# A change to a kernel

A Trainium2 kernel in raw Bass. Each change is traced through the code before it is run; then its result is given, and at the end why.

## The inputs

From the reference program:

~~~python
D_MODEL = 1024
BATCH = 1
SEQ = 512
DEPTH = 1
DEC_BATCH = 1
DEC_SEQ = 32
PAST_LEN = 128
CHUNK = 64
Q_BLOCK = 128
H_A = 8
DH_A = 64
WA = H_A * DH_A
H_B = 8
DK_B = 64
DV_B = 128
QK_B = H_B * DK_B
V_B = H_B * DV_B
CONV_W = 4
CONV_DIM = 2 * QK_B + V_B
N_GROUPS = 4
EXPERTS_PER_GROUP = 8
N_EXPERTS = N_GROUPS * EXPERTS_PER_GROUP
TOP_K = 2
D_EXPERT = 512
MOE_BLOCK = 128
EPS = 1e-6
IN_SPLITS = (WA, WA, WA, H_A, QK_B, QK_B, V_B, H_B, H_B, V_B, D_MODEL, D_MODEL)
D_IN = 3 * WA + H_A + 2 * QK_B + V_B + 2 * H_B + V_B + 2 * D_MODEL
kernel_name = "fox_gdn_hier_moe_streaming_step"
_drawn_inputs = setup_inputs
def setup_inputs(seed: int = 0) -> dict:
    key = jax.random.key(seed)
    ks = jax.random.split(key, 32)
    f32 = jnp.float32
    L = DEPTH
    def nrm(k, shape, scale):
        return jax.random.normal(k, shape, f32) * scale
    def gain(k, shape):
        return 1.0 + 0.05 * jax.random.normal(k, shape, f32)
    dt = jnp.exp(jax.random.uniform(ks[13], (L, H_B), f32, math.log(0.001), math.log(0.1)))
    return {
        "x_prompt": nrm(ks[0], (BATCH, SEQ, D_MODEL), 1.0),
        "x_sample": nrm(ks[1], (DEC_BATCH, DEC_SEQ, D_MODEL), 1.0),
        "cache_fox_k": nrm(ks[2], (L, DEC_BATCH, PAST_LEN, H_A, DH_A), 1.0),
        "cache_fox_v": nrm(ks[3], (L, DEC_BATCH, PAST_LEN, H_A, DH_A), 1.0),
        "cache_fox_logf": jax.nn.log_sigmoid(1.0 + jax.random.normal(ks[4], (L, DEC_BATCH, PAST_LEN, H_A), f32)),
        "state_gdn": nrm(ks[5], (L, DEC_BATCH, H_B, DK_B, DV_B), 0.1),
        "state_gdn_conv": nrm(ks[6], (L, DEC_BATCH, CONV_W - 1, CONV_DIM), 1.0),
        "g_mix": gain(ks[7], (L, D_MODEL)),
        "w_in": nrm(ks[8], (L, D_MODEL, D_IN), D_MODEL ** -0.5),
        "b_f": 1.0 + 0.1 * jax.random.normal(ks[9], (L, H_A), f32),
        "g_qnorm": gain(ks[10], (L, DH_A)),
        "g_knorm": gain(ks[11], (L, DH_A)),
        "w_conv": nrm(ks[12], (L, CONV_W, CONV_DIM), CONV_W ** -0.5),
        "a_log": jnp.log(jax.random.uniform(ks[14], (L, H_B), f32, 1.0, 16.0)),
        "dt_bias": dt + jnp.log(-jnp.expm1(-dt)),
        "g_onorm": gain(ks[15], (L, DV_B)),
        "b_gate": nrm(ks[16], (L, 2 * D_MODEL), 0.1),
        "w_br_a": nrm(ks[17], (L, WA, D_MODEL), WA ** -0.5),
        "w_br_b": nrm(ks[18], (L, V_B, D_MODEL), V_B ** -0.5),
        "w_out": nrm(ks[19], (L, D_MODEL, D_MODEL), D_MODEL ** -0.5),
        "g_ffn": gain(ks[20], (L, D_MODEL)),
        "w_grp": nrm(ks[21], (L, D_MODEL, N_GROUPS), D_MODEL ** -0.5),
        "b_grp": nrm(ks[22], (L, N_GROUPS), 0.01),
        "w_exp": nrm(ks[23], (L, D_MODEL, N_EXPERTS), D_MODEL ** -0.5),
        "b_exp": nrm(ks[24], (L, N_EXPERTS), 0.01),
        "w_e1": nrm(ks[25], (L, N_EXPERTS, D_MODEL, D_EXPERT), D_MODEL ** -0.5),
        "w_e3": nrm(ks[26], (L, N_EXPERTS, D_MODEL, D_EXPERT), D_MODEL ** -0.5),
        "w_e2": nrm(ks[27], (L, N_EXPERTS, D_EXPERT, D_MODEL), D_EXPERT ** -0.5),
    }
def setup_inputs(seed=0):
    import zlib
    import numpy as np
    out = dict(_drawn_inputs(seed))
    spreads = {}
    factors = {'b_grp': 2.777, 'b_exp': 4.275}
    for name, (base, spread) in spreads.items():
        noise = np.random.default_rng([zlib.crc32(name.encode()), seed]).standard_normal(out[name].shape)
        drawn = base * np.exp(spread * noise) if base else spread * noise
        out[name] = __import__('jax').numpy.asarray(drawn.astype(out[name].dtype))
    for name, factor in factors.items():
        out[name] = (out[name] * factor).astype(out[name].dtype)
    return out
~~~

## The kernel

This version passes the check below. Parts that the changes do not touch are left out, as marked.

~~~python
from contextlib import ExitStack
import concourse.bass as bass
from concourse import mybir
DT = mybir.dt
F32, F32R, I32, U32 = DT.float32, DT.float32r, DT.int32, DT.uint32
ALU = mybir.AluOpType
ACT = mybir.ActivationFunctionType
AX = mybir.AxisListType
D = 1024
KD = D // 128
NS, NP = 32, 512
NT = NS + NP
HALF = NT // 2
TILES = [(0, NS)] + [(NS + 128 * i, 128) for i in range(NP // 128)]
H, DH = 8, 64
DV = 128
PAST = 128
# ... lines 18 to 20 left out
NCC = CONV_CH // 128
# ... lines 22 to 32 left out
PAIR = 32 + H
LOW_HEADS = 4
C_FQ, C_FK, C_FV = 0, WA, 2 * WA
C_LOGF = 3 * WA
C_CONV = C_LOGF + H
# ... lines 38 to 42 left out
FOX0 = 1 + NCC
GATE_B = [37, 38, 39, 40, 45, 47, 49, 51]
BRANCH_B = [41, 42, 43, 44, 46, 48, 50, 52]
GA0 = 53
EARLY_PARTS = [(BRANCH_B[0], h, d) for h in range(2) for d in range(LOW_HEADS)]
class Marks:
    def __init__(self, sem, names):
        self.sem, self.at, self.made = sem, {n: i + 1 for i, n in enumerate(names)}, 0
# ... lines 51 to 57 left out
    def __init__(self, eng, sem, start=0):
        self.eng, self.sem, self.n = eng, sem, start
# ... lines 60 to 68 left out
    def sb(self, name, shape, dt=F32, ctx=None, high=False):
        size = 4
        for n in shape[1:]:
            size *= n
        size = -(-size // 32) * 32
        low, top = -(-self.nc.sbuf_base // 32) * 32, self.nc.sbuf_top // 32 * 32
        at = top - size if high else low
        for a, b in sorted(self.live, reverse=high):
            if (at >= b) if high else (at + size <= a):
                break
            at = min(at, a - size) if high else max(at, b)
        assert low <= at <= top - size, (name, size, sorted(self.live))
        span = (at, at + size)
        self.live.append(span)
        (ctx or self.top).callback(self.live.remove, span)
        self.at[name] = at
        return self.nc.alloc_sbuf_tensor_at(name, shape, dt, offset=at)
# ... lines 86 to 95 left out
    def sem(self, name, ctx=None):
        s = self.nc.alloc_semaphore(name=name)
        if ctx is None:
            self.stage_sems.append(s)
        return s
# ... lines 101 to 114 left out
def build(nc, ins, outs):
    k = Kernel(nc, ins, outs)
    k.chains = {}
    with k.top:
# ... lines 119 to 123 left out
        k.bank = [k.top.enter_context(nc.psum_tensor(f"bank{b}", [128, 512], F32)) for b in range(8)]
        k.table = nc.dram_tensor("token_rows", [NT, D], F32).ap()
        k.ytok = nc.dram_tensor("choice_rows", [4 * NT, D // 2], F32).ap()
# ... lines 127 to 133 left out
        with ExitStack() as mixer:
            k.mixer = mixer
            k.ident, k.ones, k.striu = (k.sb(name, [128, 128]) for name in ("ident", "ones", "striu"))
            k.eps, k.one = (k.sb(name, [128, 1]) for name in ("eps", "one"))
            mixer_tensors(k)
            conv_ctx = mixer.enter_context(ExitStack())
            k.conv_ctx = conv_ctx
            k.fox_ctx, k.triu_ctx = mixer.enter_context(ExitStack()), mixer.enter_context(ExitStack())
            with ExitStack() as k.stream_ctx:
                small = [(0, w_in_cols(k, C_LOGF, H)), (32, w_in_cols(k, C_BETA, H)), (64, w_in_cols(k, C_DECAY, H))]
                columns = [C_CONV + 128 * c for c in range(NCC)] + [C_FQ + 128 * c for c in range(12)] + \
# ... lines 145 to 171 left out
                k.ms = k.over("mix_sample", [128, 2, KD, NS], F32R, "late", 4 * 2 * KD * NP)
# ... lines 173 to 178 left out
def start(k):
    nc, i = k.nc, k.i
    k.head_ones = k.sb("head_ones", [128, 128], F32, k.mixer)
# ... lines 182 to 188 stand in the diff
    k.gk = k.sb("gk", [128, 1], F32, k.mixer)
    k.go = k.sb("go", [128, 1], F32, k.mixer)
    k.bgate = k.sb("bgate", [128, 16], F32, k.mixer)
    k.lastT = k.sb("conv_lastT", [96, 128], F32, k.mixer)
# ... lines 193 to 200 stand in the diff
    xn = k.sb("nt_xn", [128, 2, D], F32, k.stage)
    g_mix = k.sb("g_mix_rows", [128, D], F32, k.stage)
    junk, rt, rr = k.junk, stat[:, 1], stat[:, 2]
    filled, ints, done, early = (k.sem("const_" + n) for n in ("filled", "ints", "done", "early"))
# ... lines 205 to 212 left out
    with nc.Block() as block:
        @block.vector
        def _(v):
# ... lines 216 to 218 left out
            nc.vector.memset(k.striu[:], 1.0).then_inc(early, 1)
# ... lines 220 to 242 left out
            for t, (c0, n) in enumerate(TILES):
                if t + 2 < 5:
                    normalise(t + 2)
                for b in range(2):
                    v.wait_ge(hi_done, 2 * t + b + 1)
                    nc.vector.tensor_tensor(k.xlo[:, 4 * b:4 * b + 4, c0:c0 + n],
                                            k.bank[4 + 2 * (t % 2) + b][:, 0:4 * n].rearrange("p (k n) -> p k n", k=4),
                                            k.xhi[:, 4 * b:4 * b + 4, c0:c0 + n].bitcast(F32),
                                            ALU.subtract).then_inc(lo_done, 1)
        @block.gpsimd
        def _(g):
            g.wait_ge(early, 1)
# ... lines 255 to 278 left out
        def _(sp):
            for t, (c0, n) in enumerate(TILES):
                src = i["x_sample"][0] if t == 0 else i["x_prompt"][0, 128 * (t - 1):128 * t, :]
                sp.dma_start(x[0:n, t, :], src).then_inc(x_loaded[t], 16)
                if t == 0:
                    sp.dma_start(g_mix[:], i["g_mix"].broadcast_to([128, D])).then_inc(gain, 16)
# ... lines 285 to 289 left out
            with nc.allow_non_contiguous_dma(reason="small parameters"):
# ... lines 291 to 303 left out
                for dst, src in loads:
                    sp.dma_start(dst, src).then_inc(k.small_in, 16)
                k.small_loads = 16 * len(loads)
        @block.scalar
        def _(a):
            c = k.chain(a, "scalar")
            a.wait_ge(early, 1)
            def squares(t):
# ... lines 312 to 314 left out
                nc.scalar.activation(rt[0:n, t:t + 1], stat[0:n, 0, t:t + 1], ACT.Sqrt, bias=k.eps[0:n, :],
                                     scale=1.0 / D).then_inc(rms, 1)
            def high(t):
                c0, n = TILES[t]
                a.wait_ge(moved, t + 1)
                for b in range(2):
                    nc.scalar.activation(k.xhi[:, 4 * b:4 * b + 4, c0:c0 + n],
                                         k.bank[4 + 2 * (t % 2) + b][:, 0:4 * n].rearrange("p (k n) -> p k n", k=4),
                                         ACT.Copy).then_inc(hi_done, 1)
# ... lines 324 to 357 left out
class Stream:
# ... lines 359 to 367 left out
        self.bank = bank or (lambda c, h: k.bank[2 * (c % 2) + h])
# ... lines 369 to 374 left out
        before = sum(1 for j in range(c) if self.emptier[j] == self.emptier[c])
        eng.wait_ge(self.emptied_of(c), 2 * before + h + 1)
    def load(self, sp, c):
# ... lines 378 to 380 left out
        for dst0, src in srcs:
            w = src.shape[-1]
            sp.dma_start(self.raw[:, c % RAWS, 0:nk, dst0:dst0 + w], src).then_inc(self.loaded[c % RAWS], 16)
# ... lines 384 to 403 left out
    def part(self, pe, c, h, d):
        nk = self.chunks[c][1]
        xhi, xlo = self.k.rows[self.chunks[c][2]]
        if d == 0:
            pe.wait_ge(self.lo, c + 1)
            if self.behind(c) >= 0:
                self.wait_emptied(pe, self.behind(c), h)
        cols = slice(h * HALF, (h + 1) * HALF)
        whi, wlo = self.whi[:, c % OPS, d, :], self.wlo[:, c % RAWS, d, :]
        for n, (w, x) in enumerate(((whi, xhi), (whi, xlo), (wlo, xhi))):
            last = self.k.nc.tensor.matmul(self.bank(c, h)[:, 0:HALF], w, x[:, d, cols],
                                           start=(d == 0 and n == 0), stop=(d == nk - 1 and n == 2))
        if d == nk - 1:
            last.then_inc(self.half, 1)
    def product(self, pe, c):
        for h in range(2):
            for d in range(self.chunks[c][1]):
                self.part(pe, c, h, d)
class Fill:
    def __init__(self, stream, chunks, points, done=()):
# ... lines 424 to 427 left out
        self.parts, at = {}, 0
# ... lines 429 to 431 left out
    def halves(self, name):
        return [(c, h) for c, h, d in self.parts[name] if d == self.nk(c) - 1]
    def splits(self, name):
        return [c + LEAD for c, h in self.halves(name) if h == 0 and c + LEAD < self.n]
# ... lines 436 to 439 left out
def convolved_projections(k):
    nc = k.nc
    ctx = k.conv_ctx
# ... lines 443 to 452 stand in the diff
        k.sT = k.sb("small_cols", [96, NT], F32, ctx)
        tmp = k.sb("small_tmp", [96, 2, NT], F32, ctx)
        cin = k.sb("conv_in", [128, 2, 3 + NS + 3 + NP], F32, ctx)
        acc = k.sb("conv_acc", [128, 2, 3 + NS + NP], F32, ctx)
        last3 = k.last3
        W = 3 + NS + NP
        s = k.first_stream
        summed = k.sem("cv_summed")
# ... lines 461 to 467 stand in the diff
                      [k.bank[4:6], k.bank[6:8]])
        group_at = {6: (0, 1), 8: (2, 3), 10: (4, 5), 12: (6, 7)}
# ... lines 470 to 473 left out
        with nc.Block() as block:
# ... lines 475 to 495 left out
            def _(pe):
                for d in range(KD):
                    s.part(pe, 0, 1, d)
                for c in range(NCC):
# ... lines 500 to 509 left out
                    if c == 15:
# ... lines 511 to 517 left out
                        nc.tensor.matmul(k.bank[4][:, 40:72], k.ones[:], later, start=True, stop=True)
                        for t in range(1, 5):
                            last = nc.tensor.matmul(k.bank[5][0:H, 128 * (t - 1):128 * t], g[:, t, :], k.triu[:, 0:128],
# ... lines 521 to 528 stand in the diff
                for j in range(1, LEAD):
                    s.split_hi(a, j)
                a.wait_ge(k.small_in, k.small_loads)
                c_(nc.scalar.activation(k.sm_coef[64:72, :], k.sm_coef[64:72, :], ACT.Exp))
                c_(nc.scalar.activation(k.sm_coef[64:72, :], k.sm_coef[64:72, :], ACT.Copy, scale=-1.0))
                c_(nc.scalar.activation(k.gq[:], k.gq[:], ACT.Copy, scale=DH ** -0.5))
                s.split_hi(a, LEAD)
                for c in range(NCC):
# ... lines 537 to 545 left out
                    nc.scalar.activation(cin[:, c % 2, 6 + HALF:6 + NT], s.bank(c + 1, 1)[:, 0:HALF], ACT.Copy)\
# ... lines 547 to 551 left out
                    if c == 1:
                        s.wait_emptied(a, 0, 1)
                        c_(nc.scalar.activation(tmp[:, 0, :], k.sT[:], ACT.Abs))
# ... lines 555 to 560 stand in the diff
                    a.wait_ge(s.half, 2 * FOX0 + h + 1)
                    nc.scalar.activation(k.fT[:, 0, h * HALF:(h + 1) * HALF], s.bank(FOX0, h)[:, 0:HALF], ACT.Copy)\
                        .then_inc(s.emptied_of(FOX0), 1)
                    s.ahead(a, FOX0, h)
            @block.vector
            def _(v):
                c_ = k.chain(v, "vector")
                for dst, src in ((k.identr, k.ident), (k.selr, k.sel), (k.selpr, k.selpair)):
# ... lines 569 to 575 stand in the diff
                    c_(nc.vector.tensor_scalar(k.sT[:, h * HALF:(h + 1) * HALF], s.bank(0, h)[0:96, 0:HALF],
                                               k.sm_bias[0:96, :], k.sm_sign[0:96, :], ALU.add, ALU.mult))
                for b in range(2):
# ... lines 579 to 581 left out
                for c in range(NCC):
                    if c == 3:
                        v.wait_ge(logged, 1)
                        c_(nc.vector.scalar_tensor_tensor(out=tmp[:, 1, :], in0=k.sT[:], scalar=0.0, in1=tmp[:, 0, :],
# ... lines 586 to 596 left out
                    c_(nc.vector.tensor_scalar(ac[:, 0:W], ci[:, 0:W], k.wconv[:, 0, c:c + 1], None, ALU.mult))
                    for w in range(1, CONV_W):
# ... lines 599 to 601 left out
                        if w < CONV_W - 1:
                            c_(op)
                        else:
                            op.then_inc(summed, 1)
                    nc.vector.tensor_copy(last3[:, 0:3, c], ci[:, NS:NS + 3])
# ... lines 607 to 626 stand in the diff
        self.nsq, self.nrt, self.npairs = sq.shape[1], rt.shape[1], len(pairs)
        self.squared, self.summed, self.logged, self.rooted, self.scaled = (
            k.sem(f"{name}_{n}") for n in ("squared", "summed", "logged", "rooted", "scaled"))
# ... lines 630 to 650 left out
    def roots(self, a, group):
# ... lines 652 to 660 left out
        for j in group:
            a.wait_ge(self.logged, j + 1)
            act(self.rt[:, j % self.nrt, :], self.rt[:, j % self.nrt, :], ACT.Exp, scale=-0.5).then_inc(self.rooted, 1)
    def logs(self, a, j):
# ... lines 665 to 667 left out
        for h in range(2):
            last = self.k.nc.scalar.activation(self.rt[:, j % self.nrt, h * HALF:(h + 1) * HALF],
                                               self.pairs[j % self.npairs][h][:, 0:HALF], ACT.Ln, bias=self.k.eps[:],
                                               scale=self.items[j][4])
        last.then_inc(self.logged, 1)
    def exps(self, a, first, n):
        a.wait_ge(self.logged, first + n)
        rt = self.rt[:, first % self.nrt:first % self.nrt + n, :]
        self.k.nc.scalar.activation(rt, rt, ACT.Exp, scale=-0.5).then_inc(self.rooted, n)
    def scale(self, v, group):
# ... lines 678 to 682 left out
def delta_net(k):
# ... lines 684 to 686 left out
    NCH = NP // 128
    heads = lambda r, a: [2 * p + a for p in P4] if r == 0 else [2 * (r - 1) + a] * 4
    tiles = lambda r: [0] * 4 if r == 0 else [1, 2, 3, 4]
# ... lines 690 to 696 stand in the diff
        points.update({f"low{t}": 4, f"join{t}": 4, f"cross{t}": 4, f"last{t}": 4, f"inner{t}": 5, f"new{t}": 4, f"state{t}": 5})
    s_ = k.first_stream
    c0_ = NCC + 1
    fill = Fill(s_, range(c0_, c0_ + 20), points)
    G, nG, Gt, kf, GTs = k.G, k.nG, k.Gt, k.kf, k.GTs
    with ExitStack() as ctx:
        sb = lambda name, shape, dt=F32: k.sb("g_" + name, shape, dt, ctx)
# ... lines 704 to 709 left out
        S, Sg = sb("states", [128, 2, 4, DV]), sb("state_grown", [128, 4, DV])
# ... lines 711 to 728 left out
        sem = lambda name: k.sem("g_" + name)
        grown, loaded = sem("factors"), sem("state_loaded")
# ... lines 731 to 737 left out
        GROW = [0, 4, 1, 2, 3]
        egs, egx, qd = mark("egsum", GROW), mark("egexp", GROW), mark("qd", GROW)
# ... lines 740 to 756 left out
        before, after = lambda t: S[:, (t + 1) % 2], lambda t: S[:, t % 2]
# ... lines 758 to 761 left out
        parts = [(slice(0, NS), slice(0, 1)), (slice(0, 128), slice(1, 5))]
        norms = Norms(k, "hn", [(k.fT, c, (k.gq if c < 4 else k.gk)[:], k.head_ones, 1.0 / DH,
                                 lambda g, c=c: s_.wait_emptied(g, c0_ + c, 1)) for c in range(8)], sq, rt, [B[3:5]])
        with nc.Block() as block:
# ... lines 766 to 839 left out
            def _(pe):
                def deal(name):
                    for c, h, d in fill.parts[name]:
                        s_.part(pe, c, h, d)
                nc.tensor.transpose(B[5][0:96, 0:128], k.last3[:].rearrange("p a c -> p (a c)"), k.ident[:, :])\
                    .then_inc(last_turned, 1)
                def score(r):
# ... lines 847 to 855 left out
                    for a in A:
# ... lines 857 to 861 left out
                        if r == 0:
                            for u in P4:
                                last = nc.tensor.matmul(bank[:, u * w:u * w + w], k.selr[:, 2 * u + a, :], GTs[:, 0:NS],
                                                        start=False, stop=(u == 3))
                        else:
# ... lines 867 to 872 stand in the diff
                            at_m.wait(pe, (r - 1, a))
                    for u in P4:
# ... lines 875 to 880 left out
                deal("begin")
# ... lines 882 to 884 left out
                def keys(t):
# ... lines 886 to 1074 left out
            def _(v):
# ... lines 1076 to 1079 left out
                v.wait_ge(grown, 1)
                for a in A:
                    last = V_.tensor_copy(eglp[rows(a)], egl[rows(a), :, a::2])
                last.then_inc(grown, 1)
# ... lines 1084 to 1159 left out
                        grow_keys(t + 1)
                    next_state(t)
            @block.scalar
# ... lines 1163 to 1169 stand in the diff
                            s.wait_ge(staged[i % 2], 16 * (i // 2))
                        dst = k.fT[:, c - c0_, f] if i < 0 else stage[:, i % 2, f]
                        act(dst, s_.bank(c, h)[:, 0:HALF], ACT.Copy if i < 4 else ACT.Silu).then_inc(s_.emptied_of(c), 1)
                        s_.ahead(s, c, h)
                        if h == 1 and i >= 0:
                            s_.wait_emptied(s, c, 1)
                            s.dma_start(k.vz[i], stage[:, i % 2, :]).then_inc(staged[i % 2], 16)
                for rw, ts_ in parts:
                    act(beta[rw, ts_], k.smt[rw, ts_, 32:40], ACT.Exp)
                for rw, ts_ in parts:
                    act(eG[rw, ts_], G[rw, ts_], ACT.Exp)
                    act(kf[rw, ts_], kf[rw, ts_], ACT.Exp)
                act(egl[:], Gt[:], ACT.Exp).then_inc(grown, 1)
                keep("early")
                keep("begin")
                for r in R:
                    w = width(r)
                    for a in A:
                        decayed.wait(s, (r, a))
                        if r >= 1:
                            at_m.wait(s, (r - 1, a))
                        for u in P4:
# ... lines 1192 to 1197 stand in the diff
                    f = slice(0, 4 * width(r))
                    egs.wait(s, r)
                    if i >= 2:
                        qd.wait(s, GROW[i - 2])
                    egx.mark(act(egp[:, i % 2, f], B[4 if r == 0 else r - 1][:, f], ACT.Exp), r)
                keep("keys")
                grow(0)
                keep("egs")
# ... lines 1206 to 1280 left out
            def _(g):
                gp = nc.gpsimd
                own = Chain(g, sem("own_pool"))
                def split(name):
                    for c in fill.splits(name):
                        s_.split_lo(g, c)
                        g.wait_ge(s_.lo, c + 1)
                own(gp.memset(Y[:], 0.0))
                own(gp.memset(Ys, 0.0))
                for n, y_ in enumerate((Ys, Y[:])):
                    g.affine_select(out=y_, in_=y_, compare_op=ALU.not_equal, fill=1.0, base=0, pattern=[[1, 32], [-1, 32]],
                                    channel_multiplier=0).then_inc(unit, 1)
                    g.wait_ge(unit, n + 1)
                gp.memset(Xs[:], 0.0).then_inc(zeroed, 1)
                gp.memset(Xt[:], 0.0).then_inc(zeroed, 1)
# ... lines 1296 to 1301 stand in the diff
                    if j in split_at:
                        split(split_at[j])
                    m = 32 - j
                    outer = tmps[:, 0:j * m].rearrange("q (i n) -> q i n", i=j)
                    own(gp.tensor_tensor(outer, Us[:, 0:j, j].unsqueeze(2).broadcast_to([H, j, m]),
                                         Ys[:, j, j:32].unsqueeze(1).broadcast_to([H, j, m]), ALU.mult))
                    last = gp.tensor_tensor(Ys[:, 0:j, j:32], Ys[:, 0:j, j:32], outer, ALU.subtract)
                    if j > 1:
                        own(last)
                last.then_inc(s_solved, 1)
# ... lines 1312 to 1318 stand in the diff
                        kq.wait(g, (4, 1))
                        q, e = k.cqk[:, 0:4, 0:NS], egp[:, i % 2, 0:4 * NS].rearrange("p (u n) -> p u n", u=4)
# ... lines 1321 to 1323 left out
                def grow_state(t):
                    g.wait_ge(grown, 2)
                    if t == 0:
                        g.wait_ge(loaded, 32)
# ... lines 1328 to 1335 stand in the diff
                    split(name)
                for t in chunks:
                    for name in ("low", "join", "cross", "last", "inner"):
                        split(f"{name}{t}")
                    if t >= 2:
                        grow_state(t)
                    if t <= 2:
                        vsum.wait(g, t)
                        x = t % 2
                        own(gp.memset(Xt[0:32, x, :, 32:64], 0.0))
                        own(gp.memset(Xt[64:96, x, :, 96:128], 0.0))
                        cleared.mark(gp.memset(Xs[32:64, x, :, 0:32], 0.0), t + 2)
                        cleared.wait(g, t + 2)
                    split(f"new{t}")
                    split(f"state{t}")
def attention(k):
# ... lines 1352 to 1358 stand in the diff
    k.yah = k.sb("ya_hi", [128, 4, NT], F32R, k.mixer, high=True)
    k.yal = k.sb("ya_lo", [128, 4, NT], F32R, k.mixer, high=True)
    k.rows["ya"] = (k.yah, k.yal)
    k.part = k.sb("part", [128, KD, NT], F32, k.mixer, high=True)
    k.run(fox_heads)
    k.fox_ctx.close()
def keep_gate(k, a, c, h, dst, col):
    s = k.first_stream
    a.wait_ge(s.half, 2 * c + h + 1)
    k.nc.scalar.activation(dst[:, h * HALF:(h + 1) * HALF], s.bank(c, h)[:, 0:HALF], ACT.Tanh, bias=k.bgate[:, col:col + 1],
                           scale=0.5).then_inc(s.emptied_of(c), 1)
def head_rows(k):
    nc, ctx = k.nc, k.stage
    s_, fT, vt, kTs = k.first_stream, k.fT, k.vt, k.kTs
    sb = lambda name, shape: k.sb("f1_" + name, shape, F32, ctx)
# ... lines 1374 to 1378 left out
    points = {"s": 2}
    points.update({f"n{h}": 1 for h in range(6)})
    points.update({"x1": 8, "t1": 16, "t3": 8, "t4": 8})
    fill = Fill(s_, GATE_B[1:4], points)
# ... lines 1383 to 1387 left out
    SK = PAST + NS
    with nc.Block() as block:
        @block.sync
        def _(sp):
# ... lines 1392 to 1397 left out
            for t, (c0, n) in enumerate(TILES):
                for what, src, sem, gone in (("k", kt[0:n, t % 2, :], kc, k_out[t % 2]), ("v", vt[0:n, t, :], vc, v_out)):
# ... lines 1400 to 1402 left out
                    sp.dma_start(dst, src).then_inc(gone, 16)
# ... lines 1404 to 1416 left out
        def _(pe):
            def deal(name):
                for c, h, d in fill.parts[name]:
                    s_.part(pe, c, h, d)
# ... lines 1421 to 1461 left out
        def _(v):
            def gated(h):
                norms.scale(v, (h,))
# ... lines 1465 to 1467 left out
            def keep_keys(t):
                n = TILES[t][1]
                v.wait_ge(tk, t + 1)
                if t >= 2:
# ... lines 1472 to 1478 stand in the diff
            v.wait_ge(rest, 1)
            for f, src in ((slice(0, SK), k.bank[6][0:H, 0:SK]), (slice(SK, SK + NP), bk[0][0:H, :])):
                own(nc.vector.tensor_scalar(k.ncs[0:H, f], src, -1.0, None, ALU.mult))
                last = nc.vector.scalar_tensor_tensor(out=k.ncs[32:PAIR, f], in0=src, scalar=-1.0,
                                                      in1=k.ncs[0:H, f].bitcast(F32), op0=ALU.mult, op1=ALU.subtract)
            last.then_inc(restc, 1)
            def low_part(h):
                v.wait_ge(hi, h + 1)
                nc.vector.tensor_tensor(k.ybl[:, h, :], k.yb[:, h, :], k.ybh[:, h, :].bitcast(F32), ALU.subtract).then_inc(low, 1)
# ... lines 1488 to 1503 left out
        def _(a):
# ... lines 1505 to 1507 left out
            def keep(name):
                for c, h in fill.halves(name):
                    keep_chunk(c, h)
            def keep_values(t):
                n = TILES[t][1]
                a.wait_ge(tv, t + 1)
                nc.scalar.activation(vt[0:n, t, :], bv[t % 2][0:n, :], ACT.Copy).then_inc(vc, 1)
            def high(h):
                a.wait_ge(gate, h + 1)
                nc.scalar.activation(k.ybh[:, h, :], k.yb[:, h, :], ACT.Copy).then_inc(hi, 1)
# ... lines 1518 to 1542 left out
def fox_heads(k):
# ... lines 1544 to 1547 left out
    J = len(items)
    SK = PAST + NS
# ... lines 1550 to 1554 left out
    fill = Fill(s_, range(BRANCH_B[0], BRANCH_B[7] + 1), even(12 * 2 * KD - len(EARLY_PARTS), [f"{x}{j}" for j in range(J + 2) for x in "ab"]),
                EARLY_PARTS)
    sb = lambda name, shape, dt=F32: k.sb("f_" + name, shape, dt, ctx)
# ... lines 1558 to 1564 left out
    S, T, O, Z = k.bank[2:4], k.bank[4:6], k.bank[6], k.bank[7]
    sides = [(a, f) for a in A for f in (slice(0, SK), slice(SK, NK))]
    with nc.Block() as block:
        @block.gpsimd
        def _(g):
            def mask(j):
# ... lines 1571 to 1576 left out
                own = ncb[0:n, p % 2, :, m0:m0 + n]
                nc.gpsimd.tensor_tensor(own, own, k.causal_neg[0:n, 0:n].unsqueeze(1).broadcast_to([n, 2, n]), ALU.add)\
                    .then_inc(masked, 1)
            def low_part(h):
                nc.gpsimd.tensor_tensor(k.ybl[:, h, :], k.yb[:, h, :], k.ybh[:, h, :].bitcast(F32), ALU.subtract).then_inc(low_heads, 1)
# ... lines 1582 to 1592 left out
        def _(pe):
            def deal(name):
                for c, h, d in fill.parts[name]:
                    if c == BRANCH_B[0] and h == 0 and d >= LOW_HEADS:
                        pe.wait_ge(low_heads, d - LOW_HEADS + 1)
                    s_.part(pe, c, h, d)
            def spread(p, i):
# ... lines 1600 to 1603 left out
                nc.tensor.matmul(Z[:, 0:n], k.selr[:, 2 * p + a, :], k.ncs[:, f], start=True, stop=True).then_inc(bias, 1)
            def scores(j):
# ... lines 1606 to 1610 left out
                for a in A:
                    b = slice(64 * a, 64 * a + 64)
                    keys = kTs[b, p, :] if t == 0 else fT[b, 4 + p, NS:NS + nk]
# ... lines 1614 to 1652 left out
        def _(v):
            own = k.chain(v, "vector")
# ... lines 1655 to 1679 left out
            def scale(j):
# ... lines 1681 to 1688 left out
            def low(j):
# ... lines 1690 to 1692 left out
                nc.vector.tensor_tensor(k.yal[:, p, c0:c0 + n], O[:, 0:n],
                                        k.yah[:, p, c0:c0 + n].bitcast(F32), ALU.subtract).then_inc(outl, 1)
# ... lines 1695 to 1704 left out
        def _(a):
            def keep(name):
                for c, h in fill.halves(name):
                    if c in GATE_B:
                        b = GATE_B.index(c)
                        if h == 0:
                            s_.wait_emptied(a, BRANCH_B[b - 4], 1)
                        keep_gate(k, a, c, h, k.sgb[:, b % 4, :], 8 + b)
                    s_.ahead(a, c, h)
            def spread(p, i):
# ... lines 1715 to 1718 left out
                nc.scalar.activation(ncb[:, p % 2, x, f], Z[:, 0:f.stop - f.start], ACT.Copy).then_inc(biasc, 1)
# ... lines 1720 to 1741 left out
            def high(j):
# ... lines 1743 to 1745 left out
                nc.scalar.activation(k.yah[:, p, c0:c0 + n], O[:, 0:n], ACT.Copy).then_inc(outh, 1)
# ... lines 1747 to 1759 left out
def mixed_rows(k):
    nc, ctx = k.nc, k.stage
    s_, mp, ms, part = k.first_stream, k.mp, k.ms, k.part
# ... lines 1763 to 1766 left out
    with nc.Block() as block:
# ... lines 1768 to 1794 left out
        def _(a):
            for c in range(KD):
# ... lines 1797 to 1808 left out
                nc.scalar.activation(ms[:, 0, c, :], tmp[:, c % 2, 0:NS], ACT.Copy, scale=0.5).then_inc(high, 1)
# ... lines 1810 to 1812 left out
        def _(v):
            for c in range(KD):
# ... lines 1815 to 1825 left out
                nc.vector.tensor_tensor(tmp[:, c % 2, :], tmp[:, c % 2, :], part[:, c, :], ALU.add).then_inc(gated, 1)
# ... lines 1827 to 1829 left out
                nc.vector.scalar_tensor_tensor(out=ms[:, 1, c, :], in0=tmp[:, c % 2, 0:NS], scalar=0.5,
                                               in1=ms[:, 0, c, :].bitcast(F32), op0=ALU.mult, op1=ALU.subtract).then_inc(low, 1)
class OutStream:
# ... lines 1833 to 1843 left out
    def load(self, sp, j):
        if j >= KD:
            sp.wait_ge(self.used, j - KD + 1)
        src = self.k.i["w_out"][0, 128 * (j % KD):128 * (j % KD) + 128, 512 * (j // KD):512 * (j // KD) + 512]
        sp.dma_start(self.raw[:, j % KD, :], src).then_inc(self.loaded[j % KD], 16)
    def split_hi(self, a, j):
# ... lines 1850 to 1852 left out
        self.k.nc.scalar.activation(self.whi[:, j % KD, :], self.raw[:, j % KD, :], ACT.Copy).then_inc(self.hi, 1)
    def split_lo(self, g, j):
        g.wait_ge(self.hi, self.turn[j] + 1)
        self.k.nc.gpsimd.tensor_tensor(self.wlo[:, j % KD, :], self.raw[:, j % KD, :], self.whi[:, j % KD, :].bitcast(F32),
                                       ALU.subtract).then_inc(self.lo, 1)
# ... lines 1858 to 1868 left out
    def second_half(self, pe, bank, t, first, chunks=range(KD)):
# ... lines 1870 to 1877 left out
def expert_tensors(k):
    nc, ctx = k.nc, k.experts
    sem = lambda name: k.sem(name, ctx)
# ... lines 1881 to 1893 left out
    k.halves = k.table.rearrange("t (two n) -> (t two) n", two=2)
# ... lines 1895 to 1901 left out
    keep = lambda name, *dims: k.sb("c_" + name, [128] + list(dims), F32, ctx)
# ... lines 1903 to 1916 left out
    k.early = lambda name, *dims, dt=F32: k.within("c_" + name, [128] + list(dims), dt, "e_w3_3", size)
    k.wr, k.br, k.gcol = k.early("w_router", KD, NL), k.early("b_router", NL), k.early("g_ffn_cols", KD)
def load_router(k, sp):
    with k.nc.allow_non_contiguous_dma(reason="router columns"):
        for dst, src in ((k.wr[:, :, 0:GROUPS], k.i["w_grp"][0].rearrange("(k p) n -> p k n", p=128)),
# ... lines 1922 to 1926 left out
            sp.dma_start(dst, src).then_inc(k.router_loaded, 16)
def expert_matrix(k, name, e):
    src = k.i[name]
    return src[0, e] if isinstance(e, int) else src[0, bass.ds(e, 1)].rearrange("o r n -> (o r) n")
def load_weights(k, sp, name, tiles, loaded, e, slot):
    src = expert_matrix(k, name, e).rearrange("(p k) n -> p (k n)", p=128)
    sp.dma_start(tiles[slot][:].rearrange("p k n -> p (k n)"), src).then_inc(loaded[slot], 16)
# ... lines 1934 to 1936 left out
def load_half(k, sp, name, tile, part, e, loaded):
    src = expert_matrix(k, name, e).rearrange("(p k) n -> p (k n)", p=128)
    half = slice(2048 * part, 2048 * part + 2048)
    sp.dma_start(tile[:].rearrange("p k n -> p (k n)")[:, half], src[:, half]).then_inc(loaded, 16)
def load_down_half(k, sp, e, slot, part, loaded):
    src = expert_matrix(k, "w_e2", e).rearrange("(a p b) n -> p a (b n)", a=2, p=128)
    sp.dma_start(k.w2[slot][:].rearrange("p (a b) n -> p a (b n)", a=2)[:, part], src[:, part]).then_inc(loaded, 16)
def load_down(k, sp, e, slot):
    src = expert_matrix(k, "w_e2", e).rearrange("(a p b) n -> p a (b n)", a=2, p=128)
    sp.dma_start(k.w2[slot][:].rearrange("p (a b) n -> p a (b n)", a=2), src).then_inc(k.w2_loaded[slot], 16)
def project_and_choose(k):
# ... lines 1948 to 1953 left out
    both, run, tmp = T("both", 3, NE), T("run", 2, NE), T("tmp", NE)
    r1, b1 = [T(f"rank_oh{j}", 2 * SLOTS) for j in range(2)], T("blk_oh", 2, NE)
    made, padded, zeroed, based, weighed, added0, added1, squared, rms, turned, moved, scored, biased, chosen, \
        counted, ranked, listed, projected, columns, inverted, k.picked, k.normed = (k.sem("c_" + n) for n in (
# ... lines 1958 to 1963 left out
    P, TA, TB, L, C, S = k.bank[0:2], k.bank[2], k.bank[3], k.bank[4:6], k.bank[6], k.bank[7]
# ... lines 1965 to 1985 left out
    def on_gpsimd(g):
# ... lines 1987 to 1993 left out
        g.iota(token_i[:, 0:1], pattern=[[0, 1]], base=2 * NP - 2 * NT, channel_multiplier=2).then_inc(made, 1)
# ... lines 1995 to 2001 left out
    def on_scalar(a):
# ... lines 2003 to 2018 left out
        for s in range(1, RING):
            nc.scalar.activation(k.xg[:, s, :], k.striu[:, 0:1].broadcast_to([128, D // 2]), ACT.Copy).then_inc(k.cleared, 1)
        a.wait_ge(based, 1)
        for i, t, c0, n in tiles:
# ... lines 2023 to 2026 left out
            nc.scalar.activation(rt[0:n, t:t + 1], s1[0:n, t:t + 1], ACT.Sqrt, bias=s0[0:n, t:t + 1],
                                 scale=1.0 / D).then_inc(rms, 1)
# ... lines 2029 to 2033 left out
            if i < 4:
                nc.scalar.activation(xn[i % 2][0:n, :].rearrange("n (k p) -> n p k", k=KD), rows, ACT.Copy,
                                     scale=rr[0:n, t:t + 1]).then_inc(k.normed, 1)
# ... lines 2037 to 2044 left out
    def on_tensor(pe):
# ... lines 2046 to 2066 left out
        def count(i, n):
# ... lines 2068 to 2071 left out
            nc.tensor.matmul(C[0:n, 0:NE], k.striu[0:n, 0:n], both[0:n, slot(i), :], start=(i == 0), stop=True).then_inc(counted, 1)
# ... lines 2073 to 2079 left out
        def first_rows(i):
            t, n = tiles[i][1], tiles[i][3]
            pe.wait_ge(columns, i + 1)
# ... lines 2083 to 2116 left out
    def on_vector(v):
# ... lines 2118 to 2137 left out
        V.tensor_tensor(k.wr[:], k.wr[:], k.gcol[:].unsqueeze(2).broadcast_to([128, KD, NL]), ALU.mult).then_inc(weighed, 1)
        v.wait_ge(squared, 5)
        V.tensor_scalar(s0[:], s0[:], 1.0 / D, EPS, ALU.mult, ALU.add).then_inc(based, 1)
        def ranks(i):
# ... lines 2142 to 2157 left out
            V.scalar_tensor_tensor(out=k.first_oh[0:n, t, :], in0=r1[0][0:n, 0:SLOTS], scalar=scaled[0:n, :], in1=other[0:n, :],
                                   op0=ALU.mult, op1=ALU.add).then_inc(columns, 1)
# ... lines 2160 to 2206 left out
def expert_blocks(k):
# ... lines 2208 to 2232 left out
    nothing = k.over("b_nothing", [128, D // 2], F32, "c_xn", 2 * D)
# ... lines 2234 to 2248 left out
    S, M, X = k.bank[7], k.bank[6], (k.bank[0], k.bank[5])
# ... lines 2250 to 2286 left out
    def products(pe, b, u, nu, d2, nd, half, m, own=False, ahead=None, halves=False):
# ... lines 2288 to 2291 left out
        for bank, w, loaded, made in ((1, k.w1, k.w1_loaded, first), (2, k.w3, k.w3_loaded, up)):
# ... lines 2293 to 2322 left out
    def scalar_part(a, b, u, nu, d2, nd, half, m, own=False, ahead=None, halves=False):
# ... lines 2324 to 2328 left out
        nc.scalar.activation(y[:], k.bank[4][:], ACT.Copy).then_inc(out, 1)
    def columns(v, b, a):
# ... lines 2331 to 2334 left out
        nc.vector.tensor_tensor(xT[:, f], X[a][:, 0:4 * SLOTS].rearrange("p (k s) -> p k s", k=4),
                                k.gain[:, f].unsqueeze(2).broadcast_to([128, 4, SLOTS]), ALU.mult).then_inc(copied, 1)
    def vector_part(v, b, u, nu, d2, nd, half, m, own=False, ahead=None, halves=False):
# ... lines 2338 to 2362 left out
    def run_blocks(eng, part, beside=lambda s: None):
# ... lines 2364 to 2384 left out
    whole = k.ytok.rearrange("(m two) n -> m (two n)", two=2)
    def load_rows(eng):
        eng.wait_ge(all_in, 1)
        for m, t in enumerate(ORDER):
            for j in range(2):
                c0, rows = NT * j + ROW0[t], TILES[t][1]
                eng.dma_start(yrows[0:rows, t, j, :], whole[c0:c0 + rows, :]).then_inc(k.got[2 * m + j], 16)
# ... lines 2392 to 2472 left out
    def on_tensor(pe):
# ... lines 2474 to 2494 left out
        def own(m, t, alone):
            rows = TILES[t][1]
            for a in range(2):
                last = nc.tensor.matmul(END[m][a][0:rows, :], last_rows[sl[a], t, 0:rows], y[sl[a], :], start=True, stop=alone)
            return last
# ... lines 2500 to 2513 left out
    def on_scalar(a):
# ... lines 2515 to 2518 left out
        def beside(b):
            if b == NE - 2:
                a.wait_ge(last_turned, 1)
                nc.scalar.activation(last_rows[:, 1:5, :], k.bank[6][:].rearrange("p (t n) -> p t n", t=4), ACT.Copy)
                nc.scalar.activation(last_rows[:, 0, 0:NS], k.bank[7][:, 0:NS], ACT.Copy).then_inc(last_kept, 1)
# ... lines 2524 to 2528 left out
    def on_vector(v):
# ... lines 2530 to 2610 left out
        V.tensor_tensor(e2[:], k.em8[:, :, 1], k.em8[:, :, 0], ALU.subtract).then_inc(diffs, 1)
# ... lines 2612 to 2690 left out
~~~

## The check

Each version is built for the chip and then run in the instruction-level simulator with its race detector on. The run must end, and the outputs must be finite and agree with the reference within bounds. A version can fail by a data race, a semaphore race, a deadlock, NaN or inf, wrong values, a read of memory that it has not written, or a refusal by the build. The simulator fills memory that was never written with NaN and refuses most reads of bytes that still belong to an earlier tile.

## Change 1, to the kernel above

~~~diff
--- before.py
+++ after.py
@@ -182,7 +182,7 @@
     k.triu = k.sb("triu", [128, 512], F32, k.triu_ctx)
     k.later_neg = k.sb("later_neg", [128, 128], F32, k.mixer)
     k.causal_neg = k.sb("causal_neg", [128, 128], F32, k.mixer)
-    k.selr = k.sb("sel_r", [PAIR, H, 128], F32R, k.mixer)
+    k.selr = k.sb("sel_r", [128, H, 128], F32R, k.mixer)
     k.wconv = k.sb("wconv", [128, CONV_W, NCC], F32, k.mixer)
     k.hist = k.sb("hist", [128, 3, NCC], F32, k.mixer)
     k.gq = k.sb("gq", [128, 1], F32, k.mixer)
@@ -193,8 +193,8 @@
     k.sm_bias = k.sb("sm_bias", [128, 1], F32, k.mixer)
     k.sm_sign = k.sb("sm_sign", [128, 1], F32, k.mixer)
     k.sm_coef = k.sb("sm_coef", [128, 1], F32, k.mixer)
-    k.sel = k.sb("sel", [PAIR, 8, 128], F32, k.start_ctx)
-    k.selpair = k.sb("selpair", [PAIR, 4, 128], F32, k.start_ctx)
+    k.sel = k.sb("sel", [128, 8, 128], F32, k.start_ctx)
+    k.selpair = k.sb("selpair", [128, 4, 128], F32, k.start_ctx)
     x = k.sb("x_in", [128, 5, D], F32, k.stage)
     k.junk = k.sb("nt_sq", [128, D], F32, k.stage)
     stat = k.sb("nt_stat", [128, 3, 5], F32, k.stage)
@@ -443,10 +443,10 @@
     k.cqk = k.sb("conv_qk", [128, 8, NT], F32, ctx)
     k.last3 = k.sb("conv_last", [128, 6, NCC], F32, k.conv_ctx)
     k.fT = k.sb("fox_cols", [128, 8, NT], F32, k.fox_ctx)
-    k.selpr = k.sb("selpair_r", [PAIR, 4, 128], F32R, k.conv_ctx)
+    k.selpr = k.sb("selpair_r", [128, 4, 128], F32R, k.conv_ctx)
     k.identr, k.negr = k.sb("ident_r", [128, 128], F32R, k.conv_ctx), k.sb("later_neg_r", [128, 4, 128], F32R, k.conv_ctx)
     k.G, k.nG, k.Gt, k.kf = (k.sb("g_" + n, [128, 5, H], F32, k.conv_ctx) for n in ("cum", "ncum", "total", "tail"))
-    k.GTs = k.sb("g_cols", [PAIR, NT], F32R, k.conv_ctx)
+    k.GTs = k.sb("g_cols", [128, NT], F32R, k.conv_ctx)
     G, nG, Gt, kf, GTs = k.G, k.nG, k.Gt, k.kf, k.GTs
     convolved = lambda c: k.cqk[:, c, :] if c < 8 else k.cv[:, c - 8, :]
     with ExitStack() as ctx:
@@ -461,7 +461,10 @@
         act_done = k.sem("cv_silu")
         logged, rows, turned, copied = (k.sem("sm_" + n) for n in ("logged", "rows", "turned", "copied"))
         kept = k.sem("cv_kept")
-        cumulated = k.sem("g_cumulated")
+        cumulated, cum_high = k.sem("g_cumulated"), k.sem("g_cum_high")
+        cum_rows = [(slice(0, NS), slice(0, 1), k.bank[4][0:NS, 72:80].unsqueeze(1)),
+                    (slice(0, 128), slice(1, 5), k.bank[4][:, 0:4 * H].rearrange("p (t h) -> p t h", t=4))]
+        cum_columns = [(k.bank[4][0:H, 128:128 + NS], slice(0, NS)), (k.bank[5][0:H, 0:NP], slice(NS, NT))]
         norms = Norms(k, "l2", [(k.cqk, c, DH ** -0.5 if c < 4 else 1.0, k.head_ones, 1.0,
                                  lambda g, c=c: g.wait_ge(act_done, c + 1)) for c in range(8)],
                       k.sb("l2_sq", [128, 4, NT], F32, ctx), k.sb("l2_rt", [128, 4, NT], F32, ctx),
@@ -521,8 +524,7 @@
                                                     start=True, stop=True)
                         last.then_inc(cumulated, 1)
                 s.product(pe, FOX0)
-                for d in range(KD):
-                    s.part(pe, FOX0 + 1, 0, d)
+                s.product(pe, FOX0 + 1)
             @block.scalar
             def _(a):
                 c_ = k.chain(a, "scalar")
@@ -555,6 +557,15 @@
                         c_(nc.scalar.activation(tmp[:, 1, :], tmp[:, 0, :], ACT.Exp, scale=-1.0))
                         nc.scalar.activation(tmp[:, 0, :], tmp[:, 1, :], ACT.Ln, bias=k.one[0:96, :]).then_inc(logged, 1)
                     norms.roots(a, group_at.get(c - 1, ()))
+                a.wait_ge(cumulated, 1)
+                for rw, ts_, src in cum_rows:
+                    nc.scalar.activation(G[rw, ts_], src, ACT.Copy)
+                for rw, ts_, src in cum_rows:
+                    nc.scalar.activation(nG[rw, ts_], src, ACT.Copy, scale=-1.0)
+                nc.scalar.activation(Gt[:], k.bank[4][:, 32:72].rearrange("p (t h) -> p t h", t=5), ACT.Copy)
+                for src, f in cum_columns:
+                    last = nc.scalar.activation(GTs[0:H, f], src, ACT.Copy)
+                last.then_inc(cum_high, 1)
                 for h in range(2):
                     if h == 1:
                         silu(a, NCC - 1)
@@ -569,7 +580,7 @@
                     full = tuple(slice(None) for _ in dst.shape)
                     nc.vector.tensor_copy(dst[full], src[full])
                 nc.vector.tensor_copy(k.negr[:], k.later_neg[:].unsqueeze(1).broadcast_to([128, 4, 128]))
-                c_(nc.vector.tensor_copy(GTs[0:32], k.ident[0:32, 64:65].broadcast_to([32, NT])))
+                c_(nc.vector.tensor_copy(GTs[:], k.striu[:, 0:1].broadcast_to([128, NT])))
                 v.wait_ge(k.small_in, k.small_loads)
                 for h in range(2):
                     v.wait_ge(s.half, h + 1)
@@ -607,20 +618,11 @@
                     nc.vector.tensor_copy(last3[:, 3:6, c], ci[:, 3 + NT:6 + NT]).then_inc(kept, 1)
                     v.wait_ge(kept, c + 1)
                     norms.scale(v, group_at.get(c - 1, ()))
-                v.wait_ge(cumulated, 1)
-                parts = [(slice(0, NS), slice(0, 1)), (slice(0, 128), slice(1, 5))]
-                columns = [(k.bank[4][0:H, 128:128 + NS], slice(0, NS)), (k.bank[5][0:H, 0:NP], slice(NS, NT))]
-                for src, f in columns:
-                    last = nc.vector.tensor_copy(GTs[0:H, f], src)
-                nc.vector.tensor_copy(G[0:NS, 0], k.bank[4][0:NS, 72:80])
-                nc.vector.tensor_copy(G[:, 1:5], k.bank[4][:, 0:4 * H].rearrange("p (t h) -> p t h", t=4))
-                c_(last)
-                c_(nc.vector.tensor_copy(Gt[:], k.bank[4][:, 32:72].rearrange("p (t h) -> p t h", t=5)))
-                for src, f in columns:
+                v.wait_ge(cum_high, 1)
+                for src, f in cum_columns:
                     nc.vector.tensor_tensor(GTs[32:PAIR, f], src, GTs[0:H, f].bitcast(F32), ALU.subtract)
-                for rw, ts_ in parts:
+                for rw, ts_, src in cum_rows:
                     nc.vector.tensor_tensor(kf[rw, ts_], Gt[rw, ts_], G[rw, ts_], ALU.subtract)
-                    nc.vector.tensor_scalar(nG[rw, ts_], G[rw, ts_], -1.0, None, ALU.mult)
 class Norms:
     def __init__(self, k, name, items, sq, rt, pairs):
         self.k, self.items, self.sq, self.rt, self.pairs = k, items, sq, rt, pairs
@@ -690,7 +692,7 @@
     width = lambda r: NS if r == 0 else 128
     rows = lambda a: slice(64 * a, 64 * a + 64)
     ra = [(r, a) for r in R for a in A]
-    points = {"conv": 24, "begin": 4, "score0": 12, "score1": 12, "score2": 12, "score3": 12, "score4": 8, "keys": 4, "egs": 8,
+    points = {"conv": 32, "begin": 4, "mid": 4, "score0": 8, "score1": 10, "score2": 10, "score3": 10, "score4": 6, "keys": 4, "egs": 8,
               "grown": 8, "n0": 6, "n1": 8, "n2": 6, "n3": 10, "inner": 4, "sample": 10, "n4": 8, "n5": 8, "n6": 8,
               "solve0": 6, "solve1": 4, "solve2": 2, "held": 4, "upd": 4, "first": 4, "ready": 4}
     for t in range(1, 5):
@@ -867,6 +869,7 @@
                             last = nc.tensor.matmul(bank[:], k.selr[:, heads(r, a)[0], :], GTs[:, NS:NT], start=False, stop=True)
                         decayed.mark(last, (r, a))
                     if r == 0:
+                        deal("mid")
                         pe.wait_ge(last_kept, 1)
                     for a in A:
                         if r >= 1:
@@ -1163,7 +1166,7 @@
             def _(s):
                 act = nc.scalar.activation
                 def keep(name):
-                    for c, h in [(c0_ + 1, 0)] if name == "early" else fill.halves(name):
+                    for c, h in [(c0_ + 1, 0), (c0_ + 1, 1)] if name == "early" else fill.halves(name):
                         f, i = slice(h * HALF, (h + 1) * HALF), c - c0_ - 8
                         s.wait_ge(s_.half, 2 * c + h + 1)
                         if i >= 2 and h == 0:
@@ -1192,6 +1195,8 @@
                             h, t, o = heads(r, a)[u], tiles(r)[u], slice(u * w, u * w + w)
                             last = act(dec[0:w, a, o], B[3 * a + 1][0:w, o], ACT.Exp, bias=nG[0:w, t, h:h + 1])
                         dec_m.mark(last, (r, a))
+                    if r == 0:
+                        keep("mid")
                     keep(f"score{r}")
                 def grow(i):
                     r = GROW[i]
@@ -1296,6 +1301,7 @@
                 s_.split_lo(g, c0_ + 1 + LEAD)
                 g.wait_ge(s_.lo, c0_ + 2 + LEAD)
                 split("begin")
+                split("mid")
                 g.wait_ge(s_in, 16)
                 split_at = {26: "score0", 22: "score1", 17: "score2", 11: "score3"}
                 for j in range(31, 0, -1):
@@ -1312,7 +1318,7 @@
                 g.wait_ge(s_solved, 1)
                 for i, r in enumerate(GROW):
                     if i == 2:
-                        for name in ("score4", "keys", "egs"):
+                        for name in ("score4", "keys", "egs", "grown", "n0", "n1"):
                             split(name)
                     egx.wait(g, r)
                     if r == 0:
@@ -1328,8 +1334,7 @@
                     else:
                         state.wait(g, t - 1)
                     sg.mark(gp.tensor_tensor(Sg[:], before(t), eglp[:, t, :].unsqueeze(2).broadcast_to([128, 4, DV]), ALU.mult), t)
-                split("grown")
-                for j in range(4):
+                for j in (2, 3):
                     split(f"n{j}")
                 grow_state(0)
                 for name in ("inner", "sample", "n4", "n5", "n6", "solve0", "solve1", "solve2", "held", "upd", "first", "ready"):
@@ -1352,7 +1357,7 @@
     k.vt = k.sb("fox_v", [128, 5, WA], F32, k.fox_ctx)
     k.vp = k.sb("fox_vpast", [128, WA], F32, k.fox_ctx)
     k.kTs = k.sb("fox_kT_s", [128, 4, PAST + NS], F32, k.fox_ctx)
-    k.ncs = k.sb("fox_nc", [PAIR, PAST + NS + NP], F32R, k.fox_ctx)
+    k.ncs = k.sb("fox_nc", [128, PAST + NS + NP], F32R, k.fox_ctx)
     k.sgb = k.sb("gate_b", [128, 4, NT], F32, k.fox_ctx)
     k.run(head_rows)
     k.triu_ctx.close()
@@ -1472,7 +1477,7 @@
                     v.wait_ge(k_out[t % 2], 16 * (t // 2))
                 nc.vector.tensor_copy(kt[0:n, t % 2, :], bk[t % 2][0:n, :]).then_inc(kc, 1)
             own = k.chain(v, "vector")
-            own(nc.vector.tensor_copy(k.ncs[0:32], k.ident[0:32, 64:65].broadcast_to([32, SK + NP])))
+            own(nc.vector.tensor_copy(k.ncs[:], k.striu[:, 0:1].broadcast_to([128, SK + NP])))
             v.wait_ge(past, 1)
             nc.vector.tensor_copy(kTs[:, :, 0:PAST], bk[1][:].rearrange("p (c n) -> p c n", c=4)).then_inc(pastc, 1)
             nc.vector.tensor_copy(kTs[:, :, PAST:SK], fT[:, 4:8, 0:NS])
~~~

### Trace

1. Diff, in order.
 - `start`: `sel_r`, `sel`, `selpair` grow from PAIR=40 to 128 partitions.
 - `convolved_projections`: `selpr` and `GTs` also become 128 partitions. New `cum_high`, `cum_rows`, `cum_columns` appear.
 - PE: both halves of chunk FOX0+1 are multiplied there.
 - ACT takes over G, nG, Gt and GTs[0:H] from banks 4 and 5. DVE keeps GTs[32:PAIR] and kf.
 - The GTs fill covers 128 rows from `striu` column 0.
 - `delta_net`: `points` is re-cut with a new "mid". PE deals it, ACT keeps it, GpSimd splits it. "early" takes two halves. The splits of grown, n0 and n1 move to i == 2.
 - `attention`/`head_rows`: `ncs` is 128 rows, zero-filled from `striu`.

2. Space. `sb` sums `shape[1:]` only, so a wider partition dimension adds no bytes per partition.

3. Are the fills zero? `striu` is memset to 1.0, then cut by code left out. `nc.tensor.matmul(C[0:n, 0:NE], k.striu[0:n, 0:n]...)` uses it as a strict prefix count, and `k.striu[:, 0:1].broadcast_to` clears `k.xg`, so column 0 is zero on all 128 rows. It lives in `k.mixer`, like the masks used by both later stages. Shapes: [128, 544] for GTs and [128, 160+512] for ncs. Both fills write every row, then rows 0:8 and 32:40 are overwritten. In the 128-row contractions `selr[:, ...]` against `GTs[:, NS:NT]`, `GTs[:, 0:NS]` and `ncs[:, f]`, the added moving rows are 0.0.

4. Are rows 40..127 of `sel` and `selpair` written before `tensor_copy(dst[full], src[full])`? Their writers sit in left-out lines of `start`, so this cannot be read. Rows 8..31 already had to be written, and nothing printed limits that writer to 40 rows. No printed line shows a fault.

5. ACT block. `a.wait_ge(cumulated, 1)` follows its loop over c=0..15. Shapes: `bank[4][0:32, 72:80].unsqueeze(1)` is [32,1,8] into G[0:32, 0:1]; columns 0:32 as [128,4,8] go into G[:, 1:5]; 32:72 as [128,5,8] into Gt; [8,32] and [8,512] into GTs. ScalarE may read PSUM. Copy with scale=-1.0 is already used on `sm_coef`.

6. Race between engines? The GTs fill goes through the DVE chain `c_` before the small columns are made. Those feed `logged`, the c == 3 work and PE's `g`, hence `cumulated`, hence ACT's write of GTs[0:8]. The route from c == 3 to `g` is partly left out, but the old kernel drew the same data through it. The last ACT copy carries `cum_high`. The Trainium skill's PSUM page makes ScalarE a strict FIFO queue with updates firing on completion, so G, nG and Gt are also finished. DVE reads the cumulated sums in banks 4 and 5 only after `v.wait_ge(cum_high, 1)`, hence never alongside ACT.

7. Can ACT's new wait hang? PE makes `cumulated` at c == 15, needing DVE's small-column work and the release of banks 4/5 by norms item 6, whose scaling group runs at c=13 (`group_at` 12). ACT's later work is silu(15), emptying FOX0 and `s.ahead(a, FOX0, h)`. No printed edge closes a cycle.

8. PE `s.product(pe, FOX0 + 1)`: chunk 18, h=1. At d == 0 it needs lo ≥ 19, already met for h=0, and any `behind` chunk's h=1 emptying, which ACT performs without needing (18,1). `half` is 38 after it. Which bank holds (18,1)? The choice is left out. Scores take `B[3*a+1]` among others, norms B[3:5], the transpose B[5], and the default 0..3 would meet scores; the old code already held (18,0) across this boundary.

9. Recount of points. Old to egs: 24+4+48+8+4+8 = 96. New: 32+4+4+8+10+10+10+6+4+8 = 96. Later offsets stay. conv = chunks 17 and 18 (32 parts); begin = (19,0) d0-3; mid = (19,0) d4-7; score0 = (19,1); score1 = (20,0) and two parts of (20,1); score2 = the rest plus four of (21,0); score3 ends (21,0); score4 ends (21,1); keys ends (22,0); egs = (22,1).
 "early" now keeps (18,0) and (18,1), exactly what "conv" added, so no half is kept twice or dropped.

10. First trip of PE and ACT. "begin" at (19,0) d=0 waits lo ≥ 20 and the emptying of the chunk behind it; ACT's "early" precedes "begin". After both `decayed.mark` of r=0, PE deals "mid" with no wait (d ≥ 4), giving half=39. ACT, past `decayed.wait(s, (0, a))`, keeps "mid" at 2*19+0+1=39. That agrees.

11. GpSimd `split("mid")` is chunk 19+LEAD, formerly in score0 at j=26. It needs ACT's `ahead` in keep("mid"), which needs only r=0 decays. Neither uses `s_in` or the solve. Then score1 splits 20+LEAD (formerly in score2) and score3 21+LEAD. LEAD is at least 2 by `range(1, LEAD)`; with 2, PE meets (21,0) in score2 after the "mid" split and (22,0) in score4 after score1's. No shortage.

12. At i == 2 GpSimd now also splits grown, n0, n1. Offsets: grown 96-104 ends (23,0), so it splits 23+LEAD. n0 104-110 ends nothing; n1 110-118 ends (23,1), h=1, no split. The new wait is thus only on ACT's keep("grown"). Does ACT pass a wait on GpSimd first? `qd.wait(s, GROW[i - 2])`: grow(2) needs qd 0, grow(3) needs qd 4, both from i=0,1; grow(4) needs qd of r=1, marked after this split. If grow(4) came before keep("grown"), the two would wait for ever. The printed order is keep("keys"), grow(0), keep("egs"); the rest is left out, so the cycle is possible but not shown.

13. After the loop `for j in (2, 3)` splits n2 (24+LEAD) and n3; n0, n1 and grown are not repeated. All splits occur once, in chunk order.

14. Weighing. Counts, shapes, fills and the ACT/DVE handover close. The riskiest new access is DVE's read of G, Gt and banks 4/5 written or read by ACT, closed by `v.wait_ge(cum_high, 1)`. The residual risk is the moved split of "grown" against grow(4), a hang. On the printed lines the forecast is a pass.

Verdict before the run: it passes the check (chance of passing: 66 in 100).

### Result

The version passed the check. It also gave the right result on a Trainium2 chip.

## Why change 1 passed

A near version failed with a data race:

~~~text
PsumBankConflict: PSUM bank conflict (core 0): DVE READ(bank4) and the earlier Activation READ(bank4) both use PSUM bank 4, partitions 0-31, and nothing orders them: the earlier instruction is Activation instruction #163 and engine DVE is only synchronized with Activation instructions through #160.
Prior Instruction I-1770 : ACT Activation out=[dt.float32@g_total_376_set:[[40, 128], [1, 40]]] in=[dt.float32@bank4_set+32:[[512, 128], [1, 40]], 0, 1, 0] func=ActivationFunctionType.Copy 
[cut]
~~~

From that version to this one:

~~~diff
--- before.py
+++ after.py
@@ -561,10 +561,10 @@
                 for rw, ts_, src in cum_rows:
                     nc.scalar.activation(G[rw, ts_], src, ACT.Copy)
+                for rw, ts_, src in cum_rows:
+                    nc.scalar.activation(nG[rw, ts_], src, ACT.Copy, scale=-1.0)
+                nc.scalar.activation(Gt[:], k.bank[4][:, 32:72].rearrange("p (t h) -> p t h", t=5), ACT.Copy)
                 for src, f in cum_columns:
                     last = nc.scalar.activation(GTs[0:H, f], src, ACT.Copy)
                 last.then_inc(cum_high, 1)
-                for rw, ts_, src in cum_rows:
-                    nc.scalar.activation(nG[rw, ts_], src, ACT.Copy, scale=-1.0)
-                nc.scalar.activation(Gt[:], k.bank[4][:, 32:72].rearrange("p (t h) -> p t h", t=5), ACT.Copy)
                 for h in range(2):
                     if h == 1:
@@ -623,7 +623,5 @@
                     nc.vector.tensor_tensor(GTs[32:PAIR, f], src, GTs[0:H, f].bitcast(F32), ALU.subtract)
                 for rw, ts_, src in cum_rows:
-                    n = ts_.stop - ts_.start
-                    whole = k.bank[4][rw, 32 + H * ts_.start:32 + H * ts_.stop].rearrange("p (t h) -> p t h", t=n)
-                    nc.vector.tensor_tensor(kf[rw, ts_], whole, G[rw, ts_], ALU.subtract)
+                    nc.vector.tensor_tensor(kf[rw, ts_], Gt[rw, ts_], G[rw, ts_], ALU.subtract)
 class Norms:
     def __init__(self, k, name, items, sq, rt, pairs):
~~~

ScalarE and DVE both read banks 4 and 5 for the cumulated sums. `last.then_inc(cum_high, 1)` sits on the second `GTs[0:H, f]` copy, after ScalarE's `G`, `nG` and `Gt` copies from bank 4. DVE reads the same bank only after `v.wait_ge(cum_high, 1)`. The Trainium skill's PSUM page gives both halves of the deciding rule: ScalarE's queue is strict FIFO with engine-attached updates firing on completion, and two engines on one bank and quadrant collide even when both only read.

In the near version two `nG` copies and the `Gt` copy followed the increment. The message fits the count: DVE is synchronized through Activation instruction #160, which fits the signalling copy, and #163 is three later, with output `g_total` and input `bank4_set+32`. The part shown does not print the DVE instruction; likely it is the first `GTs[32:PAIR, f]` subtract, which reads `bank[4][0:H, ...]`, or the `kf` subtract that read bank 4 then.

The moved copies put every such ScalarE read ahead of the signal. `kf` now takes `Gt` from SBUF, which the same wait covers. The order with only one of the two hunks is not run.

The trace in hindsight. Step 6 decided it: the last ACT copy carries `cum_high`, so G, nG and Gt are finished and DVE reads the cumulated sums in banks 4 and 5 only afterwards. Step 9 is false in "exactly what "conv" added": `conv` grew from 24 to 32 parts, adding only (18,1); (18,0) was already dealt and kept. Its conclusion stands. Step 2 is false in "sums": `size *= n` multiplies the sizes in `shape[1:]`, and the partition dimension is still left out. Step 3 is false in "It lives in `k.mixer`": `k.sb(name, [128, 128])` passes no `ctx`, so `sb` ties `striu` to `self.top`, and it is live in both stages all the same. Step 11 takes `LEAD` to be at least 2 from `range(1, LEAD)`, but that loop would merely be empty for a `LEAD` of 1, and the value is left out. Steps 3, 4, 6, 8 and 12 rested partly on left-out lines: the `striu` writer, the `sel` fill, the path to `g`, the stream's bank choice, and where `keep("grown")` falls against `grow(4)`. The passing check found no unwritten read, bank conflict or hang there, and the chip run gave the right result.

To carry over. When PSUM evacuation is split between ScalarE and DVE and a ScalarE increment is all that orders DVE behind ScalarE, check that this increment is on ScalarE's last access to that bank and quadrant, reads included, or on a later compute instruction or drain of ScalarE, and not merely after the write of the operand DVE needs.
